# A change to a kernel

A Trainium2 kernel in raw Bass. Each change is traced through the code before it is run; then its result is given, and at the end why.

## The inputs

From the reference program:

~~~python
D_MODEL = 1024
BATCH = 1
SEQ = 128
DEPTH = 2
DEC_BATCH = 1
DEC_SEQ = 1024
PAST_LEN = 128
GRID_W = 64
HEAD_DIM = 64
N_EVEN = (DEPTH + 1) // 2
N_ODD = DEPTH // 2
Q_BLOCK = 128
A_HEADS = D_MODEL // 128
A_KV_HEADS = A_HEADS // 4
A_WINDOW = 128
A_BLOCK = 128
ROPE_BASE = 10000.0
HY_CH = D_MODEL // 2
HY_ORDER = 2
HY_SHORT = 3
HY_EMB = 33
HY_FILT_W = 64
HY_FAST_DECAY = 0.3
HY_SLOW_DECAY = 1.5
HY_DECAY_TARGET = 1e-2
HY_SHIFT = 0.05
C_HEADS = D_MODEL // 128
C_SHORT = 3
C_CHUNK = 64
D_HEADS = D_MODEL // 128
NA_KH_MAX = 8
NA_KW = 16
N_EXPERTS = 16
EC_CAPACITY = 2
MOE_D_FF = D_MODEL
EPS = 1e-6
NEG_INF = -1e30
A_Q_W = A_HEADS * HEAD_DIM
A_KV_W = A_KV_HEADS * HEAD_DIM
EVEN_IN = A_Q_W + 2 * A_KV_W + 3 * HY_CH
EVEN_MIX = A_Q_W + HY_CH
C_W = C_HEADS * HEAD_DIM
D_W = D_HEADS * HEAD_DIM
ODD_IN = 4 * C_W + 4 * C_HEADS + 3 * D_W
ODD_MIX = C_W + D_W
kernel_name = 'hybrid_diffusion_trunk_step'
~~~

The reference program's inputs, by name, type and shape:

~~~text
x_prompt: float32 [1, 128, 1024]
x_sample: float32 [1, 1024, 1024]
cache_attn_k: float32 [1, 1, 128, 2, 64]
cache_attn_v: float32 [1, 1, 128, 2, 64]
state_delta: float32 [1, 1, 2, 8, 64, 64]
cache_na_k: float32 [1, 1, 128, 8, 64]
cache_na_v: float32 [1, 1, 128, 8, 64]
c: float32 [1, 1024]
c_ctx: float32 [1024]
w_ada: float32 [2, 1024, 6144]
b_ada: float32 [2, 6144]
norm_mix: float32 [2, 1024]
norm_ffn: float32 [2, 1024]
norm_final: float32 [1024]
even_w_in: float32 [1, 1024, 2304]
even_w_out: float32 [1, 1024, 1024]
attn_sink: float32 [1, 8]
hy_conv_w: float32 [1, 3, 1536]
hy_conv_b: float32 [1, 1536]
hy_w1: float32 [1, 33, 64]
hy_b1: float32 [1, 64]
hy_w2: float32 [1, 64, 64]
hy_b2: float32 [1, 64]
hy_w3: float32 [1, 64, 2048]
hy_freq: float32 [1, 64]
hy_skip: float32 [1, 2, 512]
odd_w_in: float32 [1, 1024, 3616]
odd_w_out: float32 [1, 1024, 1024]
gdn_conv_w: float32 [1, 3, 1536]
gdn_a_log: float32 [1, 2, 8]
gdn_dt_bias: float32 [1, 2, 8]
gdn_norm: float32 [1, 64]
na_rpb: float32 [1, 8, 15, 31]
moe_router: float32 [2, 1024, 16]
moe_w_gate: float32 [2, 16, 1024, 1024]
moe_w_up: float32 [2, 16, 1024, 1024]
moe_w_down: float32 [2, 16, 1024, 1024]
~~~

## The kernel

This version passes the check below. Parts that the changes do not touch are left out, as marked.

~~~python
import math
from contextlib import ExitStack
import numpy as np
import concourse.bass as bass
from concourse import mybir
F32 = mybir.dt.float32
U32 = mybir.dt.uint32
F32R = mybir.dt.float32r
ALU = mybir.AluOpType
ACT = mybir.ActivationFunctionType
AX = mybir.AxisListType
P = 128
# ... lines 13 to 20 left out
BANK = 512
# ... lines 22 to 226 left out
def project(nc, io, keep, l):
    even = l == 0
# ... lines 229 to 243 left out
    with Stage(nc, f"proj{l}") as s:
# ... lines 245 to 348 left out
        def _(act):
            norm.scalar(act, lambda eng, t: eng.wait_ge(x_in[t], 16))
            for n, (k, at, width, _) in enumerate(chunks):
                act.wait_ge(norm.taken, n + 1)
                nc.scalar.activation(hT_high[:, k, at:at + width], hT_raw[n % 3][:, 0:width], ACT.Copy).then_inc(hT_up, 1)
            for n in range(TMN):
# ... lines 355 to 357 left out
                nc.scalar.activation(out[n % 4][:], banks[n % 6][:, 0:tmw], ACT.Copy).then_inc(tm_done, 1)
            act.wait_ge(pads, 2)
            n = TMN
            for c in range(CC):
                if c >= 2:
                    act.wait_ge(zf_done, c - 1)
                for g in range(3):
                    act.wait_ge(mm_done, n + 1)
                    for lo, hi, to in ((g * TG, min((g + 1) * TG, TS), 1), (max(g * TG, TS), (g + 1) * TG, 2)):
                        if lo < hi:
                            ins = nc.scalar.activation(z[c % 2][:, lo + to:hi + to], banks[n % 6][:, lo - g * TG:hi - g * TG], ACT.Copy)
# ... lines 369 to 421 left out
class AttnPlan:
    def __init__(self, l):
        self.l = l
        self.even = l == 0
# ... lines 426 to 437 left out
        self.units = [(g, h) for g in range(len(self.groups)) for h in range(8)]
# ... lines 439 to 442 left out
    def columns(self, g):
        t, keys, cached = self.groups[g]
        return P * (len(keys) + cached)
def attention(nc, io, keep, l):
    plan = AttnPlan(l)
    even, W, nkc = plan.even, plan.W, plan.nkc
# ... lines 449 to 452 left out
    units, groups = plan.units, plan.groups
    with Stage(nc, f"attn{l}") as s:
# ... lines 455 to 469 left out
        attention_setup(nc, io, keep, plan, locals())
        attention_units(nc, io, keep, plan, locals())
def attention_setup(nc, io, keep, plan, m):
    l, even, nkc, W = plan.l, plan.even, plan.nkc, plan.W
# ... lines 474 to 478 left out
    with Stage(nc, f"attnset{l}") as s:
# ... lines 480 to 539 left out
        def _(act):
# ... lines 541 to 543 left out
            for n in range(NT):
                act.wait_ge(turned, n + 1)
                nc.scalar.activation(QT[:, :, n * P:(n + 1) * P], pq[n % 2][:].rearrange("p (j t) -> p j t", j=4),
                                     ACT.Copy, scale=HD ** -0.5).then_inc(q_taken, 1)
            if not even:
                act.wait_ge(bias_done, 2)
                nc.scalar.activation(m["bias_mid"][:, 4:8, 1:8, :], m["bias"][:, 4:8, 3:10, :], ACT.Copy)
# ... lines 551 to 610 left out
def attention_units(nc, io, keep, plan, m):
    l, even, W, units, groups = plan.l, plan.even, plan.W, plan.units, plan.groups
    tok, QT, KT, CKT, cv, sink, sc_sb, SB, v_at = (m[x] for x in ("tok", "QT", "KT", "CKT", "cv", "sink", "sc_sb", "SB", "v_at"))
    NU, NG, WB = len(units), len(groups), -(-W // BANK) * BANK
    RT = 2 if even else 1
    row0 = 0 if even else MIX
    with Stage(nc, f"attnrun{l}") as s:
# ... lines 618 to 623 left out
        pT = s.sb("pT", [P, 2, W])
# ... lines 625 to 630 left out
        p_turned, pT_done, pv_done, rinv_done, o_done, o_turned, oT_done = (
            s.sem(n) for n in ("p_turned", "pT_done", "pv_done", "rinv_done", "o_done", "o_turned", "oT_done"))
# ... lines 633 to 656 left out
        for u in range(NU):
# ... lines 658 to 661 left out
        def slot_free(eng, what):
            n = turns.index(what)
            if n >= RT:
                kind, i = turns[n - RT]
                eng.wait_ge(pT_done if kind == "p" else oT_done, i + 1)
            return pt[n % RT]
        def slot(what):
            return pt[turns.index(what) % RT]
        def scores(pe, u):
            g, h = units[u]
            t, keys, cached = groups[g]
            j, half = plan.chunk_half(h)
# ... lines 674 to 677 left out
            at, kv = W - plan.columns(g), plan.kv_chunk(h)
# ... lines 679 to 689 left out
        def turn_probs(pe, u):
            n = plan.columns(units[u][0]) // P
# ... lines 692 to 695 left out
            mm.then_inc(p_turned, 1)
        def values(pe, u):
            g, h = units[u]
            t, keys, cached = groups[g]
            at = P * plan.kv_chunk(h) + HD * plan.chunk_half(h)[1]
# ... lines 701 to 705 left out
            pe.wait_ge(pT_done, u + 1)
            for i, v in enumerate(tiles):
                mm = nc.tensor.matmul(po[:, h, :], pT[:, u % 2, i * P:(i + 1) * P], v, start=i == 0, stop=i == len(tiles) - 1)
            mm.then_inc(pv_done, 1)
        def turn_outputs(pe, g):
            dst = slot_free(pe, ("o", g))
            pe.wait_ge(o_done, g + 1)
            for j in range(4):
                mm = nc.tensor.transpose(dst[:, j * P:(j + 1) * P], o_sb[:, g % 2, 2 * j:2 * j + 2, :], keep.ident[:])
            mm.then_inc(o_turned, 1)
        @blk.tensor
        def _(pe):
            scores(pe, 0)
            scores(pe, 1)
            for u in range(NU):
                turn_probs(pe, u)
                if u + 2 < NU:
                    scores(pe, u + 2)
                if u >= 1:
                    values(pe, u - 1)
                if u % 8 == 1 and u >= 8:
                    turn_outputs(pe, u // 8 - 1)
                if even and u in m_units:
                    g = m_units.index(u)
                    for r in range(4 * (g % 2), 4 * (g % 2) + 4):
                        pe.wait_ge(m_in[r], 16 * (g // 2 + 1))
                    if g:
                        pe.wait_ge(m_taken, g)
                    side_by_side(nc, keep.silu, m_ring[4 * (g % 2):4 * (g % 2) + 4], [m_bank(q) for q in range(4)], m_mm)
            values(pe, NU - 1)
            turn_outputs(pe, NG - 1)
            if even:
                pe.wait_ge(m_taken, MG)
                for i, rows in enumerate((64, 96)):
                    pe.wait_ge(m_flat_in[i], 16)
                    nc.tensor.transpose(pm[i][:].rearrange("p a b -> p (a b)")[:, 0:rows], m_flat[i][:], keep.ident[0:rows, 0:rows]).then_inc(m_turned, 1)
        @blk.vector
        def _(dve):
            parts = 0
            def take_probs(u):
                n = plan.columns(units[u][0])
                if u >= 2:
                    dve.wait_ge(pv_done, u - 1)
                dve.wait_ge(p_turned, u + 1)
                nc.vector.tensor_copy(pT[:, u % 2, 0:n], slot(("p", u))[:, 0:n]).then_inc(pT_done, 1)
            def take_outputs(g):
                dve.wait_ge(exp_done, 8 * (g + 1))
                nc.vector.reciprocal(rinv[:, g % 2, :], rs[:, g % 2, :]).then_inc(rinv_done, 1)
                dve.wait_ge(rinv_done, g + 1)
                dve.wait_ge(pv_done, 8 * (g + 1))
                if g >= 2:
                    dve.wait_ge(o_turned, g - 1)
                nc.vector.tensor_tensor(o_sb[:, g % 2], po[:], rinv[:, g % 2, :].unsqueeze(2).broadcast_to([P, 8, HD]), ALU.mult).then_inc(o_done, 1)
            for u in range(NU + 2):
                if u < NU:
                    g, h = units[u]
                    t, keys, cached = groups[g]
                    n = plan.columns(g)
                    at = W - n
                    dve.wait_ge(sc_done, u + 1)
                    if u >= SB:
                        dve.wait_ge(exp_done, u - SB + 1)
                    if u >= 4:
                        dve.wait_ge(exp_done, u - 3)
                    red = mx[:, u % 4:u % 4 + 1]
                    if even:
                        band = m["band"]
                        mask = band[:, 512:896] if g == 0 else band[:, 0:n]
                        nc.vector.tensor_tensor_reduce(out=sc_sb[:, u % SB, at:W], in0=psc[u % 2][:, at:W], in1=mask, scale=1.0,
                                                       scalar=sink[:, h:h + 1], op0=ALU.add, op1=ALU.max, accum_out=red).then_inc(red_done, 1)
                    elif not cached:
                        nc.vector.tensor_tensor_reduce(out=sc_sb[:, u % SB, at:W], in0=psc[u % 2][:, at:W], in1=m["zeros"][:, 0:n], scale=1.0,
                                                       scalar=-3e38, op0=ALU.add, op1=ALU.max, accum_out=red).then_inc(red_done, 1)
                    else:
                        r0 = 2 * t
                        first = 2 * keys[0] - r0
                        nrow = 2 * len(keys)
                        src = m["bias_mid"][:, h, :, :] if nrow == 10 else m["bias"][:, h, first + 6:first + 6 + nrow, :]
                        nc.vector.tensor_tensor_reduce(out=sc_sb[:, u % SB, W - P:W], in0=psc[u % 2][:, W - P:W], in1=m["zeros"][:], scale=1.0,
                                                       scalar=-3e38, op0=ALU.add, op1=ALU.max, accum_out=mx1[:, u % 4:u % 4 + 1]).then_inc(red_part, 1)
                        parts += 1
                        dve.wait_ge(red_part, parts)
                        nc.vector.tensor_tensor_reduce(out=sc_sb[:, u % SB, at:W - P], in0=psc[u % 2][:, at:W - P], in1=src.rearrange("p r c -> p (r c)"), scale=1.0,
# ... lines 789 to 795 stand in the diff
            if even:
                dve.wait_ge(m_turned, 1)
                coefficients(nc, keep, 0, 1, pm[0][:].rearrange("p a b -> p (a b)"), KD, 4 * KD)
                dve.wait_ge(m_turned, 2)
                for n in range(2):
                    coefficients(nc, keep, 1, n, pm[1][:].rearrange("p a b -> p (a b)"), 3 * KD * n, 6 * KD)
        @blk.scalar
        def _(act):
            def take_turned(g):
                if g >= 2:
# ... lines 806 to 811 stand in the diff
                act.wait_ge(neg_done, u + 1)
                if u >= 2:
                    act.wait_ge(p_turned, u - 1)
                if h == 0 and g >= 2:
                    act.wait_ge(rinv_done, g - 1)
# ... lines 817 to 823 stand in the diff
                    act.wait_ge(m_mm, 4 * (g + 1))
                    if g >= 2:
                        act.wait_ge(m_added, g - 1)
# ... lines 827 to 832 stand in the diff
            for g in range(MG):
                if g == 0:
                    pool.wait_ge(m_bias_in, 64)
                pool.wait_ge(m_taken, g + 1)
                at = slice(4 * g * MW, 4 * (g + 1) * MW)
                nc.gpsimd.tensor_tensor(m_rows[:, at], m_part[:, g % 2, :], m_rows[:, at], ALU.add).then_inc(m_added, 1)
        @blk.sync
        def _(sp):
            if even:
                m_load(sp, 0)
                m_load(sp, 1)
                for c in range(2):
                    sp.dma_start(m_rows[c:c + 1, 0:6 * D - FIRST], io["b_ada"][0:1, FIRST:6 * D]).then_inc(m_bias_in, 16)
                    sp.dma_start(m_rows[c:c + 1, 6 * D - FIRST:12 * D - FIRST], io["b_ada"][1:2, :]).then_inc(m_bias_in, 16)
            def rows_out(sp, layer):
                rest = 6 * D - FIRST
                at, width = ((0, rest), (rest, 6 * D))[layer]
                sp.wait_ge(m_added, (rest // (4 * MW), MG)[layer])
                dst = io["mrow"][layer, :, 6 * D - width:6 * D]
                sp.dma_start(dst, m_rows[:, at:at + width]).then_inc(m_out, 16)
                sp.wait_ge(m_out, 16 * (layer + 1))
                sp.dma_start(m_flat[layer][:], dst.rearrange("c (j p) -> c j p", p=P)).then_inc(m_flat_in[layer], 16)
            loads = 2
            for g, (t, _, _) in enumerate(groups):
                while loads < MG and m_units[loads - 2] <= 8 * g + 8:
                    sp.wait_ge(m_mm, 4 * (loads - 1))
                    m_load(sp, loads)
                    loads += 1
                if even and g == 5:
                    rows_out(sp, 0)
                if even and g == NG - 1:
                    rows_out(sp, 1)
                sp.wait_ge(oT_done, g + 1)
                sp.dma_start(io["mixT"][l][row0:row0 + MIX, t * P:(t + 1) * P].rearrange("(j p) t -> p j t", p=P), oT[:, g % 2]).then_inc(out[g % 2], 16)
            for i in range(2):
                sp.wait_ge(out[i], 16 * len(range(i, NG, 2)))
SIN_TURN = 2.0 * math.pi
TURN_HI = 6.28125
TURN_LO = SIN_TURN - TURN_HI
ROUND = 1.5 * 2.0 ** 23
PI_DOWN = 3.1415925
def hyena_filters(nc, io, keep):
    FW = 64
    with Stage(nc, "filt") as s:
        feats = s.sb("feats", [33, T])
        w1 = s.sb("w1", [33, FW])
        w2 = s.sb("w2", [FW, FW])
        w3 = s.sb("w3", [FW, 4 * MIX])
        cols = s.sb("cols", [FW, 3])
        fb = s.sb("fb", [FW, 2])
        arg = s.sb("arg", [FW, T])
        turns = s.sb("turns", [FW, T])
        hid = [s.sb(f"hid{i}", [FW, T]) for i in range(2)]
        win = s.sb("win", [P, NT, MIX])
        win_b = s.sb("win_b", [P, 2, MIX])
        A = s.sb("A", [P, 2, MIX])
        B = s.sb("B", [P, 2, MIX])
        absA = s.sb("absA", [P, 2, MIX])
        absB = s.sb("absB", [P, 2, MIX])
        taps = s.sb("taps", [P, NT, 2, 2 * MIX])
        ones = s.sb("ones", [P, P])
        sums_sb = s.sb("sums", [P, 2 * MIX])
        cf = s.sb("cf", [P, 2, NTS, 512])
        cfp = s.sb("cfp", [P, 2, P])
        first = s.sb("first", [P, 2, MIX])
        res = s.sb("res", [P, 2, 2, MIX])
        bk = [s.ps(f"b{i}", [P, BANK]) for i in range(2)]
        hp = s.ps("hp", [P, 4, MIX])
        sp_ = s.ps("sum", [P, 2, MIX])
        small_in, w3_in, win_in, cf_in = s.sem("small_in"), s.sem("w3_in"), s.sem("win_in"), s.sem("cf_in")
        hid_mm, arg_done, red, sin_done = s.sem("hid_mm"), s.sem("arg_done"), s.sem("reduced"), s.sem("sin_done")
        chain, h_done, ab_done, abs_done, abs_sum, taps_done, sum_done = (
            s.sem(n) for n in ("chain", "h_done", "ab_done", "abs_done", "abs_sum", "taps_done", "sum_done"))
        sum_taken, sum_turned, inv_taken = s.sem("sum_taken"), s.sem("sum_turned"), s.sem("inv_taken")
        dft_done, first_done, res_done, ones_set = s.sem("dft_done"), s.sem("first_done"), s.sem("res_done"), s.sem("ones_set")
        res_out = [s.sem(f"res_out{i}") for i in range(2)]
        blk = s.block()
        spans = [(0, 512), (512, 512), (1024, 128)]
        jobs = [(q, o, cs) for q in range(4) for o in range(2) for cs in range(2)] + [(8, o, cs) for o in range(2) for cs in range(2)]
        @blk.sync
# ... lines 913 to 982 left out
        def _(act):
# ... lines 984 to 999 left out
            for n, (q, o, cs) in enumerate(jobs):
# ... lines 1001 to 1003 left out
                nc.scalar.activation(first[:, n % 2, :], hp[:, 2 * (n % 2), :], ACT.Copy).then_inc(first_done, 1)
# ... lines 1005 to 1067 left out
def hyena_signals(nc, io, keep):
# ... lines 1069 to 1071 left out
    with Stage(nc, "hyena") as s:
# ... lines 1073 to 1177 left out
        def _(act):
            for r, (g, o) in enumerate(runs):
                for n in range(nt0[r], nt0[r + 1]):
# ... lines 1181 to 1184 left out
                    nc.scalar.activation(eoT[0:g.rows, t, part, :], bk[n % 2][0:g.rows, :], ACT.Copy).then_inc(turn_taken, 1)
                for c in range(NCH):
# ... lines 1187 to 1191 left out
                    nc.scalar.activation(odd[:, n % 2, 0:g.half], pair(n)[1][:, 0:g.half], ACT.Copy, scale=keep.tap_scale[:, g.i, at:at + 1]).then_inc(odd_done, 1)
# ... lines 1193 to 1247 left out
def mix_out(nc, io, keep, l, wall, split):
    w = io["even_w_out" if l == 0 else "odd_w_out"][0].rearrange("(k p) n -> p k n", p=P)
    with Stage(nc, f"out{l}") as s:
# ... lines 1251 to 1353 left out
        def _(act):
            def round_mix(t):
# ... lines 1356 to 1358 left out
                nc.scalar.activation(split.mix[0][t % 2][:], split.mix_raw[t % RAW][:], ACT.Copy).then_inc(mix_up, 1)
# ... lines 1360 to 1363 left out
            for k in range(KD):
                act.wait_ge(wo_in[k], 16)
                nc.scalar.activation(split.wo[0][:, k, :], wo_raw[:, k, :], ACT.Copy).then_inc(wo_up, 1)
# ... lines 1367 to 1370 left out
            for n in range(3):
                nc.scalar.activation(logT[:, n * TG:(n + 1) * TG], router_bank(n), ACT.Copy).then_inc(log_taken, 1)
# ... lines 1373 to 1442 left out
def experts(nc, io, keep, l, wall):
    FC = D // P
    weights = [io[n][l] for n in ("moe_w_gate", "moe_w_up", "moe_w_down")]
    with Stage(nc, f"moe{l}") as s:
# ... lines 1447 to 1449 left out
        slot = [s.sb(f"slot{i}", [P, 1], U32) for i in range(2)]
# ... lines 1451 to 1481 left out
        def set_slots(pool, e, par):
            nc.gpsimd.tensor_copy(slot[par][:], keep.slot_s[:, bass.ds(e, 1)])
            nc.gpsimd.tensor_copy(slotp[par][:], keep.slot_p[0:CAP_P, bass.ds(e, 1)]).then_inc(slot_set, 1)
        def fetch(pool, par):
            for dst, sl in ((xg, slot), (xgp, slotp)):
                nc.gpsimd.indirect_dma_start(out=dst[par][:], out_offset=None, in_=io["xn"],
                                             in_offset=bass.IndirectOffsetOnAxis(ap=sl[par][:, 0:1], axis=0)).then_inc(xg_in[par], 16)
        def add_back(pool, par):
            for src, sl in ((ys, slot), (yp, slotp)):
# ... lines 1491 to 1574 left out
        def _(act):
            with act.Fori(0, E // 2) as i:
                for j in range(2):
# ... lines 1578 to 1580 left out
                    for f in range(FC):
                        act.wait_ge(d_mm, i * (2 * FC) + (j * FC + f + 1))
                        nc.scalar.activation(yT[:, f, :], bk[(2 * FC + f) % 3][:, 0:SLOTS], ACT.Copy).then_inc(yT_done, 1)
# ... lines 1584 to 1668 left out
def delta_prepare(nc, io, keep, m):
    kv, QT, KT, beta, g, gc, egc, begc, incl, S = (m[x] for x in ("kv", "QT", "KT", "beta", "g", "gc", "egc", "begc", "incl", "S"))
    with Stage(nc, "gdnp") as s:
# ... lines 1672 to 1735 left out
        def _(act):
# ... lines 1737 to 1750 left out
            for t in range(NT):
                act.wait_ge(turned, t + 1)
                nc.scalar.activation(kv[:, t, 1, :], bv[t % 2][:], ACT.Copy).then_inc(v_taken, 1)
# ... lines 1754 to 1763 left out
            for t in range(NT):
                act.wait_ge(back, t + 1)
                at = slice(t * P, (t + 1) * P)
                nc.scalar.activation(QT[:, :, at], bq[t % 2][:].rearrange("p (j t) -> p j t", j=4), ACT.Copy).then_inc(back_taken, 1)
                nc.scalar.activation(KT[:, :, at], bkk[t % 2][:].rearrange("p (j t) -> p j t", j=4), ACT.Copy).then_inc(back_taken, 1)
# ... lines 1769 to 1804 left out
def delta_blocks(nc, io, keep, m):
    QT, KT, gc, beta, own = (m[x] for x in ("QT", "KT", "gc", "beta", "own"))
    with Stage(nc, "gdna") as s:
# ... lines 1808 to 1881 left out
        def _(act):
            for i in range(2):
                act.wait_ge(row_turned, i + 1)
                nc.scalar.activation(rows[:, i, :], pk[i][:, 0, :], ACT.Copy)
                nc.scalar.activation(rest[:, i, :], pk[i][0:ROWS - P, 4, :], ACT.Copy).then_inc(row_taken, 1)
            for t in range(NT):
                for dst, bank, mm, out, taken in ((kk, pk, kk_mm, kk_out, kk_taken), (qk, pq, qk_mm, qk_out, qk_taken)):
# ... lines 1889 to 1893 left out
                    nc.scalar.activation(by_head(dst[t % 2]), by_bank(bank[t % 2]), ACT.Copy).then_inc(taken, 1)
# ... lines 1895 to 1938 left out
def delta_chunks(nc, io, keep, m):
# ... lines 1940 to 1945 left out
    with Stage(nc, "gdnc") as s:
# ... lines 1947 to 1955 left out
        W = s.sb("W", HW)
# ... lines 1957 to 2078 left out
        def _(act):
            for n in range(-1, N_IT):
                live = n >= 0
                p = n + 1
                for li in range(LEVELS):
                    if live:
                        t, d, _ = items[n]
                        for hg in range(2):
# ... lines 2087 to 2089 left out
                            for h in range(4 * hg, 4 * hg + 4):
                                ins = nc.scalar.activation(W[:, h, :], ba[hg][:, h % 4, :], ACT.Copy, scale=beta[:, t, d, h:h + 1])
                            ins.then_inc(W_taken, 1)
                            if li:
                                act.wait_ge(T_turned, tt(n, li, hg))
                                nc.scalar.activation(TT[n % 2][:, 4 * hg:4 * hg + 4, :], bb[hg][:], ACT.Copy).then_inc(TT_done, 1)
# ... lines 2096 to 2230 left out
def delta_outputs(nc, io, keep, m):
    o = m["o"]
    with Stage(nc, "gdno") as s:
# ... lines 2234 to 2254 left out
        def _(act):
# ... lines 2256 to 2265 left out
            for t in range(NT):
# ... lines 2267 to 2269 left out
                nc.scalar.activation(oT[:, t % 2], bt[t % 2][:].rearrange("p (j t) -> p j t", j=4), ACT.Copy).then_inc(taken, 1)
# ... lines 2271 to 2331 left out
    none, before, after = np.zeros((P, P), f), np.where(j >= i, f(0), f(NEG)), np.where(j <= i, f(0), f(NEG))
# ... lines 2333 to 2424 left out
~~~

## The check

Each version is built for the chip and then run in the instruction-level simulator with its race detector on. The run must end, and the outputs must be finite and agree with the reference within bounds. A version can fail by a data race, a semaphore race, a deadlock, NaN or inf, wrong values, a read of memory that it has not written, or a refusal by the build. The simulator fills memory that was never written with NaN and refuses most reads of bytes that still belong to an earlier tile.

## Change 1, to the kernel above

~~~diff
--- before.py
+++ after.py
@@ -789,7 +789,7 @@
                                                        scalar=mx1[:, u % 4:u % 4 + 1], op0=ALU.add, op1=ALU.max, accum_out=red).then_inc(red_done, 1)
                     dve.wait_ge(red_done, u + 1)
                     nc.vector.tensor_scalar(neg[:, u % 4:u % 4 + 1], red, -1.0, None, ALU.mult).then_inc(neg_done, 1)
-                if 1 <= u <= NU:
+                if even and 1 <= u <= NU:
                     take_probs(u - 1)
                 if u >= 9 and (u - 9) % 8 == 0:
                     take_outputs((u - 9) // 8)
@@ -806,6 +806,12 @@
                     act.wait_ge(out[g % 2], 16 * (g // 2))
                 act.wait_ge(o_turned, g + 1)
                 nc.scalar.activation(oT[:, g % 2], slot(("o", g))[:, 0:BANK].rearrange("p (j t) -> p j t", j=4), ACT.Copy).then_inc(oT_done, 1)
+            def take_probs(u):
+                n = plan.columns(units[u][0])
+                if u >= 2:
+                    act.wait_ge(pv_done, u - 1)
+                act.wait_ge(p_turned, u + 1)
+                nc.scalar.activation(pT[:, u % 2, 0:n], slot(("p", u))[:, 0:n], ACT.Copy).then_inc(pT_done, 1)
             for u in range(NU):
                 g, h = units[u]
                 at = W - plan.columns(g)
@@ -817,7 +823,9 @@
                 end = W + 1 if even else W
                 nc.scalar.activation(prob[:, u % 2, at:end], sc_sb[:, u % SB, at:end], ACT.Exp, bias=neg[:, u % 4:u % 4 + 1],
                                      accum_out=rs[:, g % 2, h:h + 1]).then_inc(exp_done, 1)
-                if u % 8 == 3 and u >= 8:
+                if not even and u >= 1:
+                    take_probs(u - 1)
+                if u % 8 == (3 if even else 2) and u >= 8:
                     take_turned(u // 8 - 1)
                 if even and u - 1 in m_units:
                     g = m_units.index(u - 1)
@@ -827,6 +835,8 @@
                     for q in range(4):
                         ins = nc.scalar.activation(m_part[:, g % 2, q * MW:(q + 1) * MW], m_bank(q), ACT.Copy)
                     ins.then_inc(m_taken, 1)
+            if not even:
+                take_probs(NU - 1)
             take_turned(NG - 1)
         @blk.gpsimd
         def _(pool):
~~~

### Trace

1. The diff, hunk by hunk.
   - Hunk 1 (DVE): the `take_probs(u - 1)` call now runs only if `even`. In the odd layer DVE loses the waits on `pv_done` and `p_turned`, the copy into `pT`, and the `pT_done` increment.
   - Hunk 2 (ACT): a new local `take_probs` with the same two waits, an activation from `slot(("p", u))` in PSUM to `pT[:, u % 2, 0:n]`, incrementing `pT_done`.
   - Hunk 3 (ACT): for odd, `take_probs(u - 1)` follows `exp(u)`, and `take_turned` moves from `u % 8 == 3` to `2`.
   - Hunk 4 (ACT): for odd, `take_probs(NU - 1)` runs before the last `take_turned`.

2. Is each unit taken exactly once? In the odd layer ACT takes 0 at u=1, 1 at u=2, up to NU-2 at u=NU-1, then NU-1 after the loop. `pT_done` ends at NU, raised by ACT alone. In the even layer ACT calls nothing new and DVE keeps its loop, so `pT_done` has DVE alone. No semaphore gains a second incrementing engine.

3. Operands. ACT may read PSUM and write SBUF. Input and output have the same P by n shape. The odd case with `nrow == 10` has five key blocks plus at least one cached block, so n is at least 768 and the read crosses a bank. The advanced-details page of the Trainium skill says trn2 can read several PSUM banks with one instruction, and the ScalarE page allows 4K of free size there. `plan`, `units`, `slot` and `pT` are names of the enclosing function. `pT` is the same tile, made by `s.sb("pT", [P, 2, W])`, and Copy changes no value. Legal.

4. First trips, odd, RT=1. ACT u=0: `exp(0)`. PE `turn_probs(0)` writes the only slot, giving `p_turned` 1; the lines with its `exp_done` wait are left out. PE then runs `scores(2)`. ACT u=1: `exp(1)`, then `take_probs(0)` waits for `p_turned` 1 and gives `pT_done` 1. PE u=1: the slot's previous owner is p0, so it needs `pT_done` 1; it turns p1, scores 3, and `values(0)` needs `pT_done` 1. ACT u=2: `exp(2)` waits for `neg_done` 3 (from `scores(2)`, already issued by PE at u=0) and `p_turned` 1; `take_probs(1)` waits for 2. ACT u=3: `exp(3)`, then `take_probs(2)` waits for `pv_done` 1, from `values(0)`. Each need points backwards.

5. Can `exp(u)`, now ahead of `take_probs(u-1)` on one queue, form a cycle? It needs `scores(u)`, issued in PE trip u-2 right after `turn_probs(u-2)`. That turn needs the slot from p(u-3), taken by ACT in trip u-2, which is earlier. It also needs `exp(u-2)`, earlier too. DVE's reduction of u needs `exp_done` u-3 and u-SB+1, and ACT has passed u in exps. No cycle there, so long as SB is at least 1.

6. The group boundary, where RT=1 is tight. The lines filling `turns` are left out; PE's order is p8, p9, o0, p10.
   - PE u=8: `turn_probs(8)` needs `pT_done` 8, ACT trip 8. Then `scores(10)`, and `values(7)` gives `pv_done` 8.
   - DVE u=9: reduces 9, then `take_outputs(0)` needs `exp_done` 8 and `pv_done` 8, both reachable, and gives `o_done` 1.
   - PE u=9: `turn_probs(9)` needs `pT_done` 9 from ACT trip 9. `scores(11)`, `values(8)`, then `turn_outputs(0)` needs `pT_done` 10 and `o_done` 1.
   - ACT u=10: `exp(10)` needs score 10, issued by PE at 8. `take_probs(9)` needs `p_turned` 10 and `pv_done` 8, giving `pT_done` 10. Then `10 % 8 == 2`, so `take_turned(0)` waits for `o_turned` 1 and gives `oT_done` 1.
   - PE u=10: `turn_probs(10)` needs `oT_done` 1 and goes.
   - ACT u=11: `take_probs(10)` needs `p_turned` 11. With the old position 3, it would have stood before `take_turned(0)` and blocked; the new position resolves exactly that.

7. A middle boundary, PE u=25: `turn_outputs(2)` needs `pT_done` 26, from ACT trip 26 before its own `take_turned(2)`. That call also waits for `out[0]` at 16, met by the store of group 0 after `oT_done` 1. `take_outputs(2)` at DVE u=25 waits for `o_turned` 1, long past. The SP loop for odd needs only `oT_done` in order.

8. The end, NU = 8·NG. The last in-loop `take_turned` is at u = NU-6, group NG-2. PE runs `values(NU-1)` needing `pT_done` NU, which ACT gives after its loop from `p_turned` NU and `pv_done` NU-2. Before that, PE `values(NU-2)` needs NU-1, given in trip NU-1. DVE at u=NU+1 runs `take_outputs(NG-1)` with `pv_done` NU. Then `turn_outputs(NG-1)` and ACT's final `take_turned`. All close.

9. Data hazards on the moved copy. Does writing `pT[u % 2]` meet a pending read? `act.wait_ge(pv_done, u - 1)` says `values(u-2)` has completed, since its last matmul carries the increment and matmuls complete in order. Does PE overwrite the slot while ACT reads? `slot_free` waits for `pT_done` i+1, an increment attached to ACT's read. The two ACT reads, of p9 and of o0, are separated by PE's write, itself held by `pT_done` 10; the later read waits for `o_turned`. No bank conflict from this slot.

10. What did DVE's removed waits cover besides the copy? `p_turned` u implied `exp_done` u.
    - `sc_sb` slot reuse: `dve.wait_ge(exp_done, u - SB + 1)` stands.
    - `neg`, `mx` and `mx1` at u % 4: `exp_done` u-3 stands, and that exp waited for `neg_done`, which follows the reads of `red` and `mx1`.
    - `rs`: `exp_done` 8(g+1) stands.
    - `po`: `pv_done` 8(g+1) stands in `take_outputs`.
    - `o_sb[g % 2]`: `o_turned` g-1 stands.

11. `rinv[g % 2]` is rewritten by the reciprocal before the `o_turned` wait. Is the read by group g-2's multiply known to be finished? For g=2, `exp_done` 24 required `p_turned` 22 in `exp(23)`; PE had by then passed `turn_outputs(0)`, which waits for `o_done` 1. The chain survives without the removed waits.

12. `psc[u % 2]` being refilled by `scores(u+2)`: its own waits are left out. Nothing in the diff moves the DVE reads they guard, and DVE still raises `red_done` after both partial reads in order. `prob[u % 2]` stays guarded by `act.wait_ge(p_turned, u - 1)`.

13. Tables: Copy sits in every set by the ScalarE page, so interleaving it with Exp gives right values.

14. Weighing. The nearest danger is the one-slot ring at the group boundary, step 6, closed by `u % 8 == (3 if even else 2)` placed after `take_probs(u - 1)`. The riskiest new access is ACT's write to `pT[:, u % 2, 0:n]`, closed by `act.wait_ge(pv_done, u - 1)`. No fault found; the residue lies in lines left out, such as the filling of `turns`. The forecast is that the version passes.

Verdict before the run: it passes the check (chance of passing: 93 in 100).

### Result

The version passed the check. It also gave the right result on a Trainium2 chip.

## Why change 1 passed

A near version deadlocked:

~~~text
DeadlockException: Deadlock detected!
simulate(): machine quiescent with 7 timeline(s) still parked — deadlock:
  Core 0: PE waits for ACT, ACT waits for PE.
  The program has branches, so an instruction said to be still to come may never run.
  Core 0: PE is stuck at I-16630 (EventSemaphore, just before kernel.py:695): attnrun1_oT_done (Sem229) is 0 and must be >= 1. ACT I-18396 (Activation, kernel.py:808) would add 1, but comes 1 instruction after I-18394, where ACT is stuck; 8 more instructions would add to it.
[cut]
~~~

From that version to this one:

~~~diff
--- before.py
+++ after.py
@@ -826,5 +826,5 @@
                 if not even and u >= 1:
                     take_probs(u - 1)
-                if u % 8 == 3 and u >= 8:
+                if u % 8 == (3 if even else 2) and u >= 8:
                     take_turned(u // 8 - 1)
                 if even and u - 1 in m_units:
~~~

The delicate place is the first group boundary in the odd layer. `RT` is 1 there, so probabilities and outputs pass through one PSUM slot. PE's order is p8, p9, o0, p10. For p10, `slot_free` demands `oT_done` of at least 1, which only `take_turned(0)` on ACT raises.

With `if u % 8 == (3 if even else 2) and u >= 8:` ACT trip 10 runs `take_probs(9)`, which frees the slot for o0, and then `take_turned(0)`, which frees it for p10. Trip 11's `take_probs(10)` then finds `p_turned` on its way to 11.

The near version kept `u % 8 == 3`. There `take_probs(10)` stood in front of `take_turned(0)` in trip 11: it waits for p10 to be turned, while PE waits for `oT_done` before turning it. The message shows this loop: PE is stuck with `attnrun1_oT_done` at 0, needing 1, and ACT's I-18396, which would add it, comes just after I-18394, where ACT is stuck. I-18394 is likely the copy in `take_probs(10)`; the message does not name its line.

The deciding rule comes from the code: each engine meets its blocking waits in program order, and `slot_free` passes the slot on in the order of `turns`.

The trace in hindsight. The forecast was right. Step 6 decided it: it walked p8, p9, o0, p10 and named the old position 3 as the one that would block, which the near version's run confirms. Recounted, one sentence is too general: step 5 says that the turn of p(u-2) needs the slot from p(u-3). For u = 12 the slot's previous owner is o0, so that turn needs `oT_done` 1 from ACT trip 10, which is also earlier, as step 6 walks. The other steps hold.

Steps 4 and 6 took the order in `turns` from PE's order, since its filling is left out; the result and the message bear it out. Step 10's "`p_turned` u implied `exp_done` u" rests on left-out lines of `turn_probs`, and step 12 on those of `scores`. Any guard on `po` before `values(8)` is also left out. The clean run leaves no race or deadlock from these in the simulator, and on the chip the result was right.

To carry over. When a copy that empties a shared PSUM slot moves to another engine's queue, write out the slot's owners in order and check that the new queue drains them in that same order, above all at group boundaries where the ring has one slot.
